# A change to a kernel

A Trainium2 kernel in raw Bass. Each change is traced through the code before it is run; then its result is given, and at the end why.

## The inputs

From the reference program:

~~~python
D_MODEL = 1024
BATCH = 1
SEQ = 256
DEPTH = 2
N_EVEN = (DEPTH + 1) // 2
N_ODD = DEPTH // 2
D_FF = 2816
NORM_EPS = 1e-6
ATTN_HEADS = 8
HEAD_DIM = 64
ATTN_WIDTH = ATTN_HEADS * HEAD_DIM
ROT_DIM = HEAD_DIM // 4
ROPE_THETA = 500000.0
MOBA_BLOCK = 256
MOBA_TOPK = 3
MOBA_Q_CHUNK = 32
LRU_WIDTH = 512
LRU_HEADS = 8
LRU_HEAD_DIM = LRU_WIDTH // LRU_HEADS
LRU_CONV = 4
LRU_C = 8.0
AB_IN = 3 * ATTN_WIDTH + 2 * LRU_WIDTH
AB_OUT = ATTN_WIDTH + LRU_WIDTH
SC_WIDTH = D_MODEL
SC_CONV = 3
D_MIX = D_MODEL
S5_WIDTH = D_MIX // 2
S5_GROUP_CH = 16
S5_GROUPS = S5_WIDTH // S5_GROUP_CH
S5_STATE = 64
S5_CHUNK = 128
GLA_WIDTH = D_MIX - S5_WIDTH
GLA_HEADS = 4
GLA_DK = GLA_WIDTH // 2
GLA_HEAD_K = GLA_DK // GLA_HEADS
GLA_HEAD_V = GLA_WIDTH // GLA_HEADS
GLA_GATE_RANK = 16
GLA_GATE_TAU = 16.0
GLA_CHUNK = 64
IN_SPLITS = (S5_WIDTH, S5_WIDTH + GLA_DK, S5_WIDTH + 2 * GLA_DK, S5_WIDTH + 2 * GLA_DK + GLA_WIDTH, S5_WIDTH + 2 * GLA_DK + 2 * GLA_WIDTH)
N_EXPERTS = 8
def setup_inputs(seed=0):
    out = dict(first_inputs(seed))
    for name, value in second_inputs(seed + 1).items():
        if name != "x":
            out[name + "_2"] = value
    return out
def setup_inputs(seed=0):
    import zlib
    import numpy as np
    out = dict(_drawn_inputs(seed))
    spreads = {}
    factors = {'lru_gate_a_b': 7.186,
     'lru_gate_x_b': 7.593,
     'mod_b_2': 3.749,
     's5_lam_re_2': 64.0,
     's5_lam_im_2': 29.344,
     's5_log_dt_2': 32.472,
     's5_b_re_2': 33.512,
     's5_b_im_2': 43.824,
     's5_c_re_2': 46.816,
     's5_c_im_2': 40.544,
     's5_b_glu_2': 51.32,
     'gla_b_alpha_2': 8.0,
     'gla_head_gain_2': 5.431,
     'moe_b_router_2': 4.804,
     'ln_ffn_b_2': 3.464}
    for name, (base, spread) in spreads.items():
        noise = np.random.default_rng([zlib.crc32(name.encode()), seed]).standard_normal(out[name].shape)
        drawn = base * np.exp(spread * noise) if base else spread * noise
        out[name] = jnp.asarray(drawn.astype(out[name].dtype))
    for name, factor in factors.items():
        out[name] = (out[name] * factor).astype(out[name].dtype)
    return out
~~~

## The kernel

This version passes the check below. Parts that the changes do not touch are left out, as marked.

~~~python
from contextlib import ExitStack
import numpy as np
import concourse.bass as bass
from concourse import mybir
F32 = mybir.dt.float32
F32R = mybir.dt.float32r
I32 = mybir.dt.int32
ALU = mybir.AluOpType
ACT = mybir.ActivationFunctionType
AX = mybir.AxisListType
P = 128
S = 256
NT = S // P
# ... lines 14 to 27 left out
SUBS = [("ffn", NF1), ("ab", 10), ("ffn", NF1), ("ffn", NF1), ("c", 11), ("ffn", NF1),
# ... lines 29 to 53 left out
        self.eng, self.sem, self.n, self.reg = eng, sem, 0, 0
    def link(self, ins):
        self.n += 1
        ins.then_inc(self.sem, 1)
        self.eng.wait_ge(self.sem, self.reg + self.n)
# ... lines 59 to 63 left out
def program(nc, A, out):
    with ExitStack() as ctx:
        def sb(name, shape, dt=F32):
            return ctx.enter_context(nc.sbuf_tensor(name, shape, dt))
        def sem(name):
            return ctx.enter_context(nc.semaphore(name))
# ... lines 70 to 85 left out
        small = sb("small", [P, 264])
        s5p = sb("s5p", [P, 27, 32])
# ... lines 88 to 90 left out
        scr = sb("scratch", [P, 16384])
        PA = ctx.enter_context(nc.psum_tensor("acc", [P, 4, 512], F32))
        PB = ctx.enter_context(nc.psum_tensor("work", [P, 4, 512], F32))
        def C(name, i=0, n=1):
            return col[:, COLS[name][0] + i:COLS[name][0] + i + n]
        def K(name):
            return cst[:, CONST[name][0]:CONST[name][0] + CONST[name][1]]
        ident = K("ident")
# ... lines 99 to 106 left out
        def view(at, n):
            return scr[:, at:at + n]
# ... lines 109 to 111 left out
        TMP = view(2048, 2048).rearrange("p (t d) -> p t d", t=NT)
        SG = [view(4096 + 256 * i, 256) for i in range(2)]
# ... lines 114 to 120 stand in the diff
        MW = [view(12288 + 1024 * i, 1024) for i in range(3)]
        QK = view(0, 2048).rearrange("p (k s) -> p k s", k=8)
# ... lines 123 to 133 left out
        UT = view(0, 1024).rearrange("p (k s) -> p k s", k=4)
# ... lines 135 to 138 left out
        AL, GJ = view(7680, 256), view(7936, 128)
        SC = ROW[:, 0:1536].rearrange("p (w h i) -> p w h i", w=3, h=4)
# ... lines 141 to 156 stand in the diff
        RAW_D = [raw_d[N0 % 2], raw_d[(N0 + 1) % 2], view(12288, 1024), view(13312, 1024)]
# ... lines 158 to 162 left out
        slot_share = small[:, 260:261]
# ... lines 164 to 167 left out
        place, share = (small[:, 220 + 20 * i:240 + 20 * i].rearrange("p (t e) -> p t e", t=NT) for i in range(2))
        most_members = s5i[0:1, NE:NE + 1]
        LATE_Y, LATE_T = JUNK, view(3072, S)
        cols_in, consts_in, router_in = (sem(n) for n in ("cols_in", "consts_in", "router_in"))
# ... lines 172 to 178 stand in the diff
        gu_used, d_used = sem("gu_used"), sem("d_used")
        dve_step, pool_step = sem("dve_step"), sem("pool_step")
        small_ready, c_act_done = sem("small_ready"), sem("c_act_done")
        par_exp, par_angle, par_trig, par_ready = (sem("par_" + n) for n in ("exp", "angle", "trig", "ready"))
        mod_in = [sem(f"mod_in{i}") for i in range(3)]
        mod_term, mod_sums, mod_cols, mod_copied = (sem("mod_" + n) for n in ("term", "sums", "cols", "copied"))
        silu_done, h_ready = sem("silu_done"), sem("h_ready")
        sq_done, root_done, x_done, mean_done = (sem(n) for n in ("sq_done", "root_done", "x_done", "mean_done"))
        x_first, gained, act_table = sem("x_first"), sem("gained"), sem("act_table")
        lncol_in = sem("lncol_in")
        y_first, ident_in, xt_raw = sem("y_first"), sem("ident_in"), sem("xt_raw")
        xn_done, xt_ps, xt_f, xt_h, xt_l = (sem(n) for n in ("xn_done", "xt_ps", "xt_f", "xt_h", "xt_l"))
        t_evac = sem("t_evac")
        mix_h, mix_l = sem("mix_h"), sem("mix_l")
        gt_ps = sem("gt_ps")
        a = {n: sem("ab_" + n) for n in (
            "v_sb", "rot", "roped", "scores", "masked", "nmax", "exp", "probs", "pT", "pT_sb", "av",
            "conv", "gates", "sig", "la", "ea", "neg", "root", "rec", "gelu")}
        c_x, c_y = sem("c_x_copied"), sem("c_y")
        g = {n: sem("gla_" + n) for n in (
# ... lines 199 to 204 stand in the diff
        d_landed4 = [d_landed[N0 % 2], d_landed[(N0 + 1) % 2], sem("d_landed2"), sem("d_landed3")]
        LANDED = [N0 // 2, (N0 + 1) // 2, 0, 0]
        moe_in = sem("moe_tables_in")
        moe_s = {n: sem("moe_" + n) for n in (
            "chosen", "ranks", "routed", "onehots", "gathered", "wT", "xg_f", "xg_h", "xg_l", "y", "scattered", "y_hi", "y_lo",
            "acc", "wT_sb", "hf", "hT", "hh", "gate", "base")}
        late = {n: sem("late_" + n) for n in ("gu_landed", "d_landed", "sum", "scattered", "added")}
# ... lines 212 to 223 left out
        UNIT_ORDER = {"ab": (0, (4, 5, 6, 0, 1, 2, 3, 9, 7, 8)), "mix2": (6, (9, 6, 8, 7))}
        MIXES = {"ab": 5, "c": 8, "mix2": 3}
        MSTART = [0]
        for kind, _ in SUBS:
            MSTART.append(MSTART[-1] + MIXES.get(kind, 0))
        MOD_AT = [0, 2, 3, 4]
        MOD_START = [START[b] for b in MOD_AT[0:3]] + [START[5]]
# ... lines 231 to 238 stand in the diff
            return (PA if n % 2 else PB)[:, i, 0:S]
        def turned(t, k):
            if t == 0:
                return PB[:, k // 4, (k % 4) * P:(k % 4 + 1) * P]
            bank = (PB[:, 2, :], PB[:, 3, :], PA[:, 0, :], PA[:, 1, :])[k // 2]
# ... lines 244 to 252 left out
        def _(sp):
            for t in range(NT):
                sp.dma_start(X[:, t, :], A["x"][t * P:(t + 1) * P, :]).then_inc(x_in[t], 16)
            sp.dma_start(cst[:, 0:P], A["consts"][:, 0:P]).then_inc(ident_in, 16)
            sp.dma_start(col[:, :], A["cols"]).then_inc(cols_in, 16)
            def load(n, dyn=0, at=None):
                k, at = n % 2, n if at is None else at
                ge(sp, gu_lo, n - 1, dyn)
                sp.dma_start(raw_gu[k][:, :], A["w_gu"][dyn + at]).then_inc(gu_landed[k], 16)
                ge(sp, d_lo, n - 1, dyn)
                sp.dma_start(raw_d[k][:, :], A["w_d"][dyn + at]).then_inc(d_landed[k], 16)
            load(0)
            sp.dma_start(cst[:, P:NCONST], A["consts"][:, P:NCONST]).then_inc(consts_in, 16)
# ... lines 266 to 317 left out
        def _(act):
# ... lines 319 to 450 left out
            def ab(b):
# ... lines 452 to 500 left out
                act.activation(VA, PA[:, 0:2, :], ACT.Copy).then_inc(a["v_sb"], 1)
# ... lines 502 to 513 left out
                for h in range(NH):
# ... lines 515 to 517 left out
                    act.activation(PT[h % 2], PB[:, 2, 0:3 * P], ACT.Copy).then_inc(a["pT_sb"], 1)
# ... lines 519 to 526 left out
            def cmix(b):
                U = START[b]
                for n in range(8):
                    hi(U + n + 1)
                    act.wait_ge(d_used, U + n + 1)
                    act.activation(CXT[n % 2], c_bank(n, 2), ACT.Copy).then_inc(c_x, 1)
# ... lines 533 to 536 left out
            def mix2(b):
                U, n = START[b], (b - SECOND) // 2
                def keep(i, dst, used, count, scale=1.0):
                    act.wait_ge(used, count)
# ... lines 541 to 547 stand in the diff
                hi(U + 1)
                if b > SECOND:
# ... lines 550 to 552 left out
                keep(2, KG[:, 0:S], d_used, U + 1)
# ... lines 554 to 559 stand in the diff
                act.wait_ge(g["zexp"], 2 * n + 1)
                act.activation(LT, LT, ACT.Ln, bias=ones).then_inc(g["zexp"], 1)
                decay(0)
                decay(1)
                act.wait_ge(d_used, U + 3)
                act.activation(VG, PA[:, 0:2, :], ACT.Copy).then_inc(g["vg_sb"], 1)
# ... lines 566 to 573 left out
                decay(7)
                act.wait_ge(gu_used, U + 5)
                act.activation(GO, PA[:, 2:4, :], ACT.Silu).then_inc(g["gout"], 1)
                keep_u(1, d_used, U + 5)
                hi(U + 6)
# ... lines 579 to 584 stand in the diff
                        ge(act, g["sq"], 8 * n + 4 * t + h)
# ... lines 586 to 593 left out
                act.wait_ge(s["ysum"], 4 * (n + 1))
                act.activation(YT, YT, ACT.Gelu_apprx_tanh).then_inc(s["gelu"], 1)
                act.wait_ge(s["gelu"], n + 1)
                act.activation(XH[:, 0:4, :], YT, ACT.Copy).then_inc(s["yh"], 1)
                hi(U + 8)
                for t in range(4):
                    act.wait_ge(gu_used if t < 2 else d_used, U + 8)
                    act.activation(GL[:, t, :], PB[:, t, 0:S], ACT.Sigmoid, bias=C("glu_b", 4 * n + t)).then_inc(s["sig"], 1)
# ... lines 602 to 608 left out
            def moe_hi_gu(i, dyn=0):
# ... lines 610 to 612 left out
                act.activation(wh_gu[n % 2][:, :, :, :].rearrange("p a k n -> p (a k n)"),
                               RAW_GU[k] if k > 1 else RAW_GU[k][:, :], ACT.Copy).then_inc(gu_hi, 1)
            def moe_hi_d(i, dyn):
# ... lines 616 to 618 left out
                act.activation(wh_d[n % 2][:, :], RAW_D[k] if k > 1 else RAW_D[k][:, :], ACT.Copy).then_inc(d_hi, 1)
# ... lines 620 to 719 left out
        def _(dve):
            chain = Chain(dve, dve_step)
            link = chain.link
            TT, TS, STT = dve.tensor_tensor, dve.tensor_scalar, dve.scalar_tensor_tensor
# ... lines 724 to 736 left out
                def q(i):
                    return s5p[:, i, :]
# ... lines 739 to 751 left out
            def parameters_done():
                def q(i):
                    return s5p[:, i, :]
# ... lines 755 to 770 left out
                link(TT(q(21), q(21), q(22), ALU.add))
# ... lines 772 to 777 stand in the diff
                link(TT(d_, d_, one_, ALU.add))
# ... lines 779 to 782 left out
                TS(lru_k, d_, -LRU_C, None, ALU.mult).then_inc(par_ready, 1)
            def modulation_copied(i):
                v = slice(24 * i, 24 * i + 24)
                dve.wait_ge(mod_cols, i + 1)
                TT(modT[:, v], PB[:, 2, 0:24], C("mod_b", 24 * i, 24), ALU.add).then_inc(mod_copied, 1)
# ... lines 788 to 803 left out
            def pre(b):
                if b < SECOND:
                    for t in range(NT):
                        rstd(t)
                        TS(RS_DIAG[t], ident, rs[:, t:t + 1], None, ALU.mult).then_inc(xn_done, 1)
# ... lines 809 to 1030 left out
            def mix2(b):
                U, n = START[b], (b - SECOND) // 2
                lo(U + 1)
# ... lines 1034 to 1049 stand in the diff
                link(last)
                STT(LT, BT, -1.0, BT, ALU.mult, ALU.max).then_inc(g["zabs"], 1)
                lo(U + 3)
                dve.wait_ge(g["zexp"], 2 * n + 2)
                link(STT(LT, BT, 0.0, LT, ALU.min, ALU.subtract))
# ... lines 1055 to 1062 left out
                def differences(j):
# ... lines 1064 to 1068 left out
                    TT(df[:, :, 1, :], bt[:, :, 1, :], ref, ALU.subtract).then_inc(g["diff"], 1)
                    TT(df[:, :, 0, :], ref, bt[:, :, 0, :], ALU.subtract).then_inc(g["diff"], 1)
# ... lines 1071 to 1075 left out
                def masked(j):
                    dve.wait_ge(g["scores"], 9 * n + j + 2)
                    if j >= 0:
                        dve.wait_ge(g["masked"], 9 * n + j + 1)
                    if j == 0:
                        dve.tensor_copy(SC[:, 2].rearrange("p h i -> p (h i)").rearrange("p (w x) -> p w x", w=2),
                                        PB[:, 2:4, 0:2 * P]).then_inc(g["masked"], 1)
# ... lines 1083 to 1091 left out
                    last.then_inc(g["masked"], 1)
# ... lines 1093 to 1096 left out
                for j in range(8):
# ... lines 1098 to 1100 left out
                        decayed(j + 1)
                    masked(j)
# ... lines 1103 to 1111 stand in the diff
                    dve.wait_ge(g["gained"], n + 1)
                    for t in range(NT):
                        for h in range(4):
                            v = slice(h * P, (h + 1) * P)
                            last = STT(OG[:, t, v], PB[:, t, v], grs[:, 4 * t + h:4 * t + h + 1], GO[:, t, v],
                                       ALU.mult, ALU.mult)
                    last.then_inc(g["og"], 1)
                    dve.wait_ge(g["og"], n + 1)
                def mixed_heads():
# ... lines 1121 to 1161 stand in the diff
                    dve.wait_ge(s["states"], R + 1)
# ... lines 1163 to 1170 stand in the diff
                dve.wait_ge(s["yh"], n + 1)
                TT(XL[:, 0:4, :], YT, XH[:, 0:4, :].bitcast(F32), ALU.subtract).then_inc(s["yl"], 1)
                lo(U + 8)
                dve.wait_ge(s["sig"], 4 * (n + 1))
                TT(GL, GL, YT, ALU.mult).then_inc(s["gated"], 1)
# ... lines 1176 to 1180 left out
            def moe(b):
                L, key, oh1, oh2, comb, tmp, bias, w8 = rt
                m1, m2, d, ed, w1, w2 = rt1
                def over(x):
                    return x.unsqueeze(2).broadcast_to([P, NT, NE])
# ... lines 1186 to 1201 left out
                TT(d, m2, m1, ALU.subtract).then_inc(route_d, 1)
# ... lines 1203 to 1259 left out
                    TT(ACC[:, t, :], ACC[:, t, :], tile2(PB[:, 2:4, :]), ALU.add).then_inc(moe_s["acc"], 1)
# ... lines 1261 to 1321 left out
                with dve.If(most > P):
# ... lines 1323 to 1325 left out
                    with dve.Fori(0, NE) as e:
# ... lines 1327 to 1331 left out
                        TT(XGL[0], XGF_K, XGH[0].bitcast(F32), ALU.subtract).then_inc(moe_s["xg_l"], 1)
                        with dve.Fori(0, NF2) as i:
# ... lines 1334 to 1336 left out
                            TT(wl, raw_gu[0][:, :], wh.bitcast(F32), ALU.subtract).then_inc(gu_lo, 1)
                            dve.wait_ge(d_hi, q + (U1 + 1))
                            TT(wl_d[0][:, :], raw_d[0][:, :], wh_d[0][:, :].bitcast(F32), ALU.subtract).then_inc(d_lo, 1)
# ... lines 1340 to 1342 left out
                            TT(HL[0][:, 0:P], PA[:, 2, 0:P], HH[0][:, 0:P].bitcast(F32), ALU.subtract).then_inc(h_ready, 1)
# ... lines 1344 to 1355 left out
            for b, (kind, nf) in enumerate(SUBS):
                pre(b)
# ... lines 1358 to 1363 stand in the diff
                    ab(b)
                elif kind == "c":
                    cmix(b)
                elif kind == "mix2":
                    mix2(b)
# ... lines 1369 to 1372 left out
        def _(pool):
# ... lines 1374 to 1376 left out
            def table(n):
                pw = s5p[:, 2:4, 16 * n:16 * n + 16]
                t0, t1 = s5p[:, 4, 16 * n:16 * n + 16], s5p[:, 5, 16 * n:16 * n + 16]
                pool.memset(E[:, 0, :, 0:1], 1.0)
# ... lines 1381 to 1388 stand in the diff
                        pr, pi = (pw[:, c, v].unsqueeze(2).broadcast_to([P, some, w]) for c in range(2))
                        et = ET[:, t * w:(t + some) * w].rearrange("p (t s) -> p t s", t=some)
                        re0, im0 = E[:, 0, v, 0:w], E[:, 1, v, 0:w]
                        re1, im1 = E[:, 0, v, w:2 * w], E[:, 1, v, w:2 * w]
                        TT(re1, re0, pr, ALU.mult)
                        link(TT(et, im0, pi, ALU.mult))
                        link(TT(re1, re1, et, ALU.subtract))
                        TT(im1, re0, pi, ALU.mult)
# ... lines 1397 to 1409 stand in the diff
                pool.wait_ge(xt_l, 4 * (MOD_AT[i] + 1))
                def load(n, dyn=0):
                    if i or n >= 3:
                        ge(pool, mod_term, 24 * i + n - 2, dyn)
                    pool.dma_start(MW[n % 3], A["w_mod"][dyn + (24 * i + n)]).then_inc(mod_in[n % 3], 16)
# ... lines 1415 to 1427 left out
                pool.memset(small[:, 7:8], 0.0).then_inc(mod_sums, 1)
            pool.dma_start(rt[6], A["router_b"]).then_inc(router_in, 16)
            pool.dma_start(rt[7], A["first"]).then_inc(router_in, 16)
            pool.dma_start(RW[:, :, :], A["router_w"]).then_inc(router_in, 16)
            for b, (kind, _) in enumerate(SUBS):
                if b < SECOND:
                    if b:
                        pool.wait_ge(x_done, b)
                    pool.dma_start(ROW[:, 0:D], A["norm_post"][b:b + 1, :].broadcast_to([P, D])).then_inc(gain_in, 16)
                    if b == 1:
                        for j, name in enumerate(("ln_g", "ln_b")):
                            pool.dma_start(lncol[:, j, :], A[name][0:3, :].rearrange("n (k p) -> p (n k)", p=P),
                                           allow_slow_non_contiguous=True).then_inc(lncol_in, 16)
                    if b == 0:
                        pool.dma_start(LGW, A["lru_gates"]).then_inc(lruw_in, 16)
                    if b in MOD_AT:
# ... lines 1444 to 1449 stand in the diff
                pool.wait_ge(x_done, b)
                if kind == "mix2":
# ... lines 1452 to 1469 stand in the diff
                        if r == 1:
# ... lines 1471 to 1486 stand in the diff
            def mm3(out_, w, m, start, stop):
# ... lines 1488 to 1520 left out
            def pre(b):
# ... lines 1522 to 1524 left out
                for t in range(NT):
                    if b == SECOND:
                        pe.wait_ge(x_done if t else x_first, b)
                    else:
                        pe.wait_ge(xn_done, 2 * (b if b < SECOND else b - 1) + t + 1)
                    if t and b and b - 1 in MOD_AT[0:3]:
                        pe.wait_ge(mod_copied, MOD_AT.index(b - 1) + 1)
                    for k in range(KD):
                        cols_k = slice(k * P, (k + 1) * P)
                        if b < SECOND:
                            last = pe.matmul(turned(t, k), X[:, t, cols_k], RS_DIAG[t], start=True, stop=True)
                        else:
# ... lines 1537 to 1542 stand in the diff
                for k in range(KD):
                    last = pe.matmul(PB[:, 2 + k // 4, (k % 4) * P:(k % 4 + 1) * P],
                                     modT[:, m + k:m + k + 1].broadcast_to([P, P]), ident, start=True, stop=True)
# ... lines 1546 to 1559 left out
            def ffn(n0, dyn, nf, f0, fdyn):
# ... lines 1561 to 1563 left out
                with pe.Fori(0, nf // 2 - 1) as j:
                    for r in (2, 3):
# ... lines 1566 to 1571 stand in the diff
                down(n0 + nf - 1, dyn, f0 + nf - 1, fdyn, False, True)
# ... lines 1573 to 1724 left out
            def mix2(b):
# ... lines 1726 to 1757 left out
                def level(j):
# ... lines 1759 to 1763 left out
                    if j:
                        pe.wait_ge(g["masked"], 9 * n + j)
# ... lines 1766 to 1790 left out
                stream(U, t_[0:3])
# ... lines 1792 to 1797 stand in the diff
                def row_of(k):
                    return lambda n_, part: row_block(n_, part, mix(k), k == 6, k == 2)
                def heads():
                    pe.wait_ge(g["masked"], 9 * (n + 1))
# ... lines 1802 to 1809 left out
                def heads_transposed():
                    pe.wait_ge(g["og"], n + 1)
                    for t in range(NT):
                        for k in range(4):
# ... lines 1814 to 1822 stand in the diff
                        pe.wait_ge(g["u_sb"], 4 * n + 4)
# ... lines 1824 to 1855 stand in the diff
                pe.wait_ge(s["ysum"], 4 * (n + 1))
                def glu(j):
                    def block_(n_, part):
                        wh, wl = (w.rearrange("p (k n) -> p k n", k=4) for w in flat(n_, part))
                        for c in range(2):
                            m = slice(c * P, (c + 1) * P)
# ... lines 1862 to 1876 left out
            def moe(b):
                fresh[0] = None
                for t in range(NT):
                    pe.wait_ge(xt_f, 4 * (b - SECOND) + (4 if t else 2))
                    if t:
                        pe.wait_ge(xt_raw, 2 * (b - SECOND + 1))
# ... lines 1883 to 2065 left out
def kernel(**inputs):
    import concourse.bacc as bacc
    from concourse.bass_utils import run_bass_kernel_spmd
    I = {k: np.asarray(v) for k, v in inputs.items()}
# ... lines 2070 to 2150 left out
    s5_b = np.zeros((2, 8, P, 2, 2, P), np.float32)
    s5_c = np.zeros((2, P, 2, 16, 32), np.float32)
    for l in range(2):
        for c, (nb, ncm) in enumerate((("s5_b_re_2", "s5_c_re_2"), ("s5_b_im_2", "s5_c_im_2"))):
            for gr in range(32):
                st, half_ = gr // 2, gr % 2
# ... lines 2157 to 2179 left out
~~~

## The check

Each version is built for the chip and then run in the instruction-level simulator with its race detector on. The run must end, and the outputs must be finite and agree with the reference within bounds. A version can fail by a data race, a semaphore race, a deadlock, NaN or inf, wrong values, a read of memory that it has not written, or a refusal by the build. The simulator fills memory that was never written with NaN and refuses most reads of bytes that still belong to an earlier tile.

## Change 1, to the kernel above

~~~diff
--- before.py
+++ after.py
@@ -114,7 +114,10 @@
         HF = [view(4608 + 256 * i, 256) for i in range(2)]
         ACC = view(5120, 2048).rearrange("p (t d) -> p t d", t=NT)
         JUNK = view(7168, 1024)
-        E = view(8192, 8192).rearrange("p (c t s) -> p c t s", c=2, t=16)
+        HALF = S // 2
+        E = view(8192, 4096).rearrange("p (c t s) -> p c t s", c=2, t=16)
+        DECAY = view(12288, 2048).rearrange("p (t s) -> p t s", t=16)
+        BTC, LB = (view(14336 + 1024 * i, 1024).rearrange("p (c k m) -> p c k m", c=2, k=4) for i in range(2))
         ET = view(5120, 2048)
         MACC = [[view(8192 + 1024 * p, 1024) for p in range(3)]] * 3 + \
                [[ROW[:, 1024:2048], ROW[:, 2048:3072], cst[:, CONST["amask"][0]:CONST["lmask"][0]]]]
@@ -141,16 +144,21 @@
         VG = ROW[:, 1536:2560].rearrange("p (t d) -> p t d", t=NT)
         HG = ROW[:, 2560:3072]
         GO = first_net.rearrange("p (t d) -> p t d", t=NT)
-        OG = view(6656, 1024).rearrange("p (t d) -> p t d", t=NT)
-        SBM = [view(1024 + 512 * i, 512).rearrange("p (c t m) -> p c t m", c=2, t=2) for i in range(2)]
-        CS = view(2048, 1536).rearrange("p (c t h) -> p c t h", c=3, t=16)
-        CRAW = view(3584, 1024).rearrange("p (c t h) -> p c t h", c=2, t=16)
-        CT = [view(4608 + 512 * i, 512).rearrange("p (t h) -> p t h", h=32) for i in range(2)]
-        W = view(3584, 1024).rearrange("p (c t s) -> p c t s", c=2, t=2)
-        PP = [view(4608 + 512 * i, 512) for i in range(4)]
+        OG = view(1024, 1024).rearrange("p (t d) -> p t d", t=NT)
+        CS = [view(2048 + 512 * i, 512).rearrange("p (t h) -> p t h", h=32) for i in range(4)]
+        LAM_ROWS = view(4096, 1024).rearrange("p (c x) -> p c x", c=2)
+        CRAW = view(4096, 1024).rearrange("p (c t h) -> p c t h", c=2, t=16)
+        B_T = view(4096, 1024).rearrange("p (c k m) -> p c k m", c=2, k=4)
+        LIFT = view(5120, 512)
+        CT = LIFT.rearrange("p (t h) -> p t h", h=32)
+        PICK = scr[0:64, 15360:16384].rearrange("p (c x) -> p c x", c=2)
+        LAM_T = s5p[0:64, 6:10, :].rearrange("p a b -> p (a b)")
+        K0 = view(7168, 512).rearrange("p (k m) -> p k m", k=4)
+        W = view(4096, 1024).rearrange("p (c t s) -> p c t s", c=2, t=4)
+        PP = [view(5120 + 512 * i, 512) for i in range(4)]
         TURNED = [[ROW[:, 512 * i:512 * i + 512] for i in range(4)],
                   [ROW[:, 2048:2560], HG, first_net[:, 0:512], first_net[:, 512:1024]]]
-        YT = view(6656, 1024).rearrange("p (k s) -> p k s", k=4)
+        YT = view(1024, 1024).rearrange("p (k s) -> p k s", k=4)
         GL = view(2048, 1024).rearrange("p (k s) -> p k s", k=4)
         N0, M0 = START[9], FSTART[9]
         RAW_GU = [raw_gu[N0 % 2], raw_gu[(N0 + 1) % 2], view(8192, 2048), view(10240, 2048)]
@@ -172,7 +180,7 @@
         x_in = [sem(f"x_in{t}") for t in range(NT)]
         gain_in, lruw_in, ln_in, headgain_in, alphaw_in = (
             sem(n) for n in ("gain_in", "lruw_in", "ln_in", "headgain_in", "alphaw_in"))
-        s5b_in, s5c_in = [sem(f"s5b_in{i}") for i in range(2)], sem("s5c_in")
+        s5b_in, s5c_in = sem("s5b_in"), sem("s5c_in")
         gu_landed = [sem(f"gu_landed{i}") for i in range(2)]
         d_landed = [sem(f"d_landed{i}") for i in range(2)]
         gu_hi, d_hi, gu_lo, d_lo = sem("gu_hi"), sem("d_hi"), sem("gu_lo"), sem("d_lo")
@@ -199,6 +207,7 @@
             "vg_sb", "u_sb", "z", "zabs", "zexp", "diff", "exp", "decayed", "scores", "masked", "o", "sq",
             "root", "gout", "gained", "og", "oT")}
         s = {n: sem("s5_" + n) for n in (
+            "lam_t", "lam_t_sb", "lam_rows", "lam_sb", "b_lifted", "c_lifted", "b_t", "b_t_sb", "k0", "k0_sb",
             "table", "bu", "bu_used", "states", "prod", "prod2", "y", "ysum", "gelu", "yh", "yl", "sig", "gated")}
         logits, route_d, route_e, out_done = (sem(n) for n in ("logits", "route_d", "route_e", "out_done"))
         gu_landed4 = [gu_landed[N0 % 2], gu_landed[(N0 + 1) % 2], sem("gu_landed2"), sem("gu_landed3")]
@@ -231,8 +240,8 @@
         SECOND = 6
         def s5_input(r, c):
             return PA[:, 2 * ((r + 1) % 2) + c, :]
-        def s5_output(t):
-            return PB[:, (t + 2) % 4, :]
+        def s5_output(k):
+            return PB[:, (k + 2) % 4, 0:S].rearrange("p (i c) -> p i c", i=2)
         def tile2(x):
             return x.rearrange("p a b -> p (a b)")
         def c_bank(n, i):
@@ -541,7 +550,8 @@
                     act.activation(dst, PB[:, i % 4, 0:S], ACT.Copy, scale=scale).then_inc(t_evac, 1)
                 def keep_u(t, used, count):
                     act.wait_ge(used, count)
-                    act.activation(UT[:, t, :], PA[:, t % 2, 0:S], ACT.Copy).then_inc(g["u_sb"], 1)
+                    act.activation(UT[:, t, :].rearrange("p (i c) -> p c i", i=2),
+                                   PA[:, t % 2, 0:S].rearrange("p (c i) -> p c i", i=2), ACT.Copy).then_inc(g["u_sb"], 1)
                 def decay(j):
                     act.wait_ge(g["diff"], 2 * (8 * n + j + 1))
                     act.activation(DF[j % 3], DF[j % 3], ACT.Exp, scale=1.0 / 16.0).then_inc(g["exp"], 1)
@@ -554,6 +564,8 @@
                 hi(U + 2)
                 keep(3, KG[:, S:2 * S], gu_used, U + 2)
                 keep(4, AL, gu_used, U + 2)
+                act.wait_ge(s["lam_rows"], n + 1)
+                act.activation(LAM_ROWS, PA[:, 2:4, :], ACT.Copy).then_inc(s["lam_sb"], 1)
                 hi(U + 3)
                 act.wait_ge(g["zabs"], n + 1)
                 act.activation(LT, LT, ACT.Exp, scale=-1.0).then_inc(g["zexp"], 1)
@@ -579,6 +591,10 @@
                 keep_u(2, gu_used, U + 6)
                 keep_u(3, d_used, U + 6)
                 hi_gu(U + 7)
+                act.wait_ge(s["b_t"], n + 1)
+                act.activation(B_T.rearrange("p c k m -> p c (k m)"), PB[:, 2:4, :], ACT.Copy).then_inc(s["b_t_sb"], 1)
+                act.wait_ge(s["k0"], n + 1)
+                act.activation(K0.rearrange("p k m -> p (k m)"), PB[:, 3, :], ACT.Copy).then_inc(s["k0_sb"], 1)
                 act.wait_ge(g["o"], n + 1)
                 for t in range(NT):
                     for h in range(4):
@@ -772,6 +788,9 @@
                 link(TT(q(23), q(23), q(24), ALU.subtract))
                 link(TT(q(25), q(21), q(20), ALU.mult))
                 link(TT(q(26), q(23), q(20), ALU.mult))
+                TT(q(22), q(14), q(14), ALU.mult)
+                TT(q(23), q(14), q(11), ALU.mult)
+                link(dve.tensor_copy(q(24), q(18)))
                 e_, w_, ln_, one_, d_ = lru_t
                 link(TS(d_, w_, -1.0, None, ALU.add))
                 link(TS(one_, d_, 0.0, None, ALU.is_equal))
@@ -1034,16 +1053,6 @@
                 if b > SECOND:
                     residual(b)
                 lo(U + 2)
-                dve.wait_ge(s["table"], n + 1)
-                dve.wait_ge(s5c_in, 16 * (n + 1))
-                cr, ci = (s5p[:, i, 16 * n:16 * n + 16].unsqueeze(2).broadcast_to([P, 16, 32]) for i in (25, 26))
-                TT(CT[0], CRAW[:, 0], cr, ALU.mult)
-                link(TT(CT[1], CRAW[:, 1], ci, ALU.mult))
-                TT(CS[:, 0], CT[0], CT[1], ALU.subtract)
-                link(TT(CS[:, 1], CT[1], CT[0], ALU.subtract))
-                TT(CT[0], CRAW[:, 0], ci, ALU.mult)
-                link(TT(CT[1], CRAW[:, 1], cr, ALU.mult))
-                link(STT(CS[:, 2], CT[0], -1.0, CT[1], ALU.mult, ALU.subtract))
                 dve.wait_ge(g["z"], n + 1)
                 for t in range(2):
                     last = TS(BT[:, t * S:(t + 1) * S], PB[:, 2 + t, 0:S], C("alpha_b", 2 * n + t), None, ALU.add)
@@ -1103,9 +1112,9 @@
                     if j in (0, 3, 6):
                         lo(U + 4 + j // 3)
                 def skip(t):
-                    dve.wait_ge(s["y"], 8 * n + 2 * t + 2)
-                    STT(YT[:, t, :], UT[:, t, :], C("s5_d", 4 * n + t), s5_output(t)[:, 0:S],
-                        ALU.mult, ALU.add).then_inc(s["ysum"], 1)
+                    dve.wait_ge(s["y"], 4 * n + t + 1)
+                    STT(YT[:, t, :].rearrange("p (c i) -> p i c", i=2), UT[:, t, :].rearrange("p (i c) -> p i c", i=2),
+                        C("s5_d", 4 * n + t), s5_output(t), ALU.mult, ALU.add).then_inc(s["ysum"], 1)
                 def gated_heads():
                     dve.wait_ge(g["root"], n + 1)
                     link(dve.reciprocal(grs, grs))
@@ -1121,41 +1130,43 @@
                     for t in range(NT):
                         tok = slice(t * P, (t + 1) * P)
                         mix_lo(ML[:, 4:8, tok], PB[:, t, :].rearrange("p (k s) -> p k s", k=4), MH[:, 4:8, tok])
-                PP3 = [x.rearrange("p (t s) -> p t s", t=2) for x in PP]
-                def table_pair(r):
-                    return E[:, 0, 2 * r:2 * r + 2, :], E[:, 1, 2 * r:2 * r + 2, :]
+                def table_group(r):
+                    return (E[:, c, 4 * r:4 * r + 4, :].rearrange("p t s -> p (t s)") for c in range(2))
+                W2 = [W[:, c].rearrange("p t s -> p (t s)") for c in range(2)]
                 def turn_in(r):
-                    R = 8 * n + r
-                    er, ei = table_pair(r)
-                    vr, vi = (s5_input(r, c).rearrange("p (t s) -> p t s", t=2) for c in range(2))
+                    R = 4 * n + r
+                    er, ei = table_group(r)
+                    vr, vi = (s5_input(r, c) for c in range(2))
                     dve.wait_ge(s["bu"], R + 1)
-                    TT(PP3[0], vr, er, ALU.mult)
-                    TT(PP3[1], vi, ei, ALU.mult)
-                    TT(PP3[2], vi, er, ALU.mult)
-                    TT(PP3[3], vr, ei, ALU.mult).then_inc(s["bu_used"], 1)
+                    TT(PP[0], vr, er, ALU.mult)
+                    TT(PP[1], vi, ei, ALU.mult)
+                    TT(PP[2], vi, er, ALU.mult)
+                    TT(PP[3], vr, ei, ALU.mult).then_inc(s["bu_used"], 1)
                 def turn_back(r):
-                    er, ei = table_pair(r)
+                    er, ei = table_group(r)
                     if r >= 2:
-                        dve.wait_ge(s["y"], 8 * n + r - 1)
-                    q = [x.rearrange("p (t s) -> p t s", t=2) for x in TURNED[r % 2]]
-                    TT(q[0], W[:, 0], er, ALU.mult)
-                    TT(q[1], W[:, 1], ei, ALU.mult).then_inc(s["prod"], 1)
+                        dve.wait_ge(s["y"], 4 * n + r - 1)
+                    q = TURNED[r % 2]
+                    TT(q[0], W2[0], er, ALU.mult)
+                    link(TT(q[1], W2[1], ei, ALU.mult))
+                    TT(q[0], q[0], q[1], ALU.subtract).then_inc(s["prod"], 1)
+                dve.wait_ge(s["table"], n + 1)
                 turn_in(0)
-                for r in range(8):
-                    R = 8 * n + r
+                for r in range(4):
+                    R = 4 * n + r
                     dve.wait_ge(s["bu_used"], R + 1)
                     if r:
                         dve.wait_ge(s["prod"], R)
                         dve.wait_ge(s["prod2"], R)
-                    TT(W[:, 0], PP3[0], PP3[1], ALU.add)
-                    link(TT(W[:, 1], PP3[2], PP3[3], ALU.subtract))
+                    if r == 0:
+                        dve.wait_ge(s["k0"], n + 1)
+                    TT(W2[0], PP[0], PP[1], ALU.add)
+                    link(TT(W2[1], PP[2], PP[3], ALU.subtract))
+                    decay = DECAY[:, 4 * r:4 * r + 4, :].rearrange("p t s -> p (t s)")
                     for c in range(2):
-                        for t in range(2):
-                            at = 16 * n + 2 * r + t
-                            last = dve.tensor_tensor_scan(W[:, c, t, :], s5p[:, 14, at:at + 1].broadcast_to([P, S]),
-                                                          W[:, c, t, :], 0.0, ALU.mult, ALU.add)
+                        last = dve.tensor_tensor_scan(W2[c], decay, W2[c], 0.0, ALU.mult, ALU.add)
                     last.then_inc(s["states"], 1)
-                    if r + 1 < 8:
+                    if r + 1 < 4:
                         turn_in(r + 1)
                     if r == 0:
                         gated_heads()
@@ -1163,8 +1174,9 @@
                     turn_back(r)
                     if r == 1:
                         mixed_heads()
-                    if r and r % 2 == 0:
-                        skip(r // 2 - 1)
+                    if r >= 2:
+                        skip(r - 2)
+                skip(2)
                 lo_gu(U + 7)
                 skip(3)
                 lo_d(U + 7)
@@ -1358,6 +1370,8 @@
                 if kind == "ffn":
                     ffn(START[b], 0, nf, FSTART[b], 0)
                     if b == SECOND - 1:
+                        dve.wait_ge(s["lam_t"], 1)
+                        dve.tensor_copy(LAM_T, PB[0:64, 3, 0:P]).then_inc(s["lam_t_sb"], 1)
                         modulation_copied(3)
                         modulation(3)
                 elif kind == "ab":
@@ -1381,8 +1395,15 @@
                 pool.memset(E[:, 1, :, 0:1], 0.0)
                 pool.tensor_copy(pw[:, 0], s5p[:, 11, 16 * n:16 * n + 16])
                 link(pool.tensor_copy(pw[:, 1], s5p[:, 10, 16 * n:16 * n + 16]))
+                def doubled():
+                    TT(t0, pw[:, 0], pw[:, 0], ALU.mult)
+                    link(TT(t1, pw[:, 1], pw[:, 1], ALU.mult))
+                    link(TT(pw[:, 1], pw[:, 0], pw[:, 1], ALU.mult))
+                    TT(pw[:, 0], t0, t1, ALU.subtract)
+                    link(TT(pw[:, 1], pw[:, 1], pw[:, 1], ALU.add))
+                doubled()
                 w = 1
-                while w < S:
+                while w < HALF:
                     some = min(16, 512 // w)
                     for t in range(0, 16, some):
                         v = slice(t, t + some)
@@ -1397,13 +1418,55 @@
                         link(TT(et, im0, pr, ALU.mult))
                         link(TT(im1, im1, et, ALU.add))
                     w *= 2
-                    if w < S:
-                        TT(t0, pw[:, 0], pw[:, 0], ALU.mult)
-                        link(TT(t1, pw[:, 1], pw[:, 1], ALU.mult))
-                        link(TT(pw[:, 1], pw[:, 0], pw[:, 1], ALU.mult))
-                        TT(pw[:, 0], t0, t1, ALU.subtract)
-                        link(TT(pw[:, 1], pw[:, 1], pw[:, 1], ALU.add))
+                    if w < HALF:
+                        doubled()
+                pool.memset(DECAY[:, :, 0:1], 0.0)
+                pool.tensor_copy(DECAY[:, :, 1:HALF],
+                                 s5p[:, 22, 16 * n:16 * n + 16].unsqueeze(2).broadcast_to([P, 16, HALF - 1]))
+                for c in range(2):
+                    at = 32 * c + 16 * n
+                    pool.tensor_copy(PICK[:, c].rearrange("p (t h) -> p t h", h=32),
+                                     ident[0:64, at:at + 16].unsqueeze(2).broadcast_to([64, 16, 32]))
                 pool.memset(small[:, 6:7], 0.0).then_inc(s["table"], 1)
+            def s5_loads(n):
+                for q in range(4):
+                    for c in range(2):
+                        pool.dma_start(BTC[32 * q:32 * q + 32, c, :, :],
+                                       A["s5_b"][n, q // 2:8:2, 32 * q:32 * q + 32, c, q % 2, :]
+                                       .rearrange("k h m -> h k m")).then_inc(s5b_in, 16)
+            def outputs_lifted(n):
+                def over(i):
+                    return s5p[:, i, 16 * n:16 * n + 16].unsqueeze(2).broadcast_to([P, 16, 32])
+                pool.wait_ge(s5c_in, 16 * (n + 1))
+                cr, ci, lr, li = over(25), over(26), over(23), over(24)
+                TT(CT, CRAW[:, 0], cr, ALU.mult)
+                link(TT(CS[0], CRAW[:, 1], ci, ALU.mult))
+                link(TT(CS[0], CT, CS[0], ALU.subtract))
+                TT(CT, CRAW[:, 0], ci, ALU.mult)
+                link(TT(CS[1], CRAW[:, 1], cr, ALU.mult))
+                link(TT(CS[1], CT, CS[1], ALU.add))
+                link(pool.tensor_scalar(CS[1], CS[1], -1.0, None, ALU.mult))
+                TT(CT, CS[0], lr, ALU.mult)
+                link(TT(CS[2], CS[1], li, ALU.mult))
+                link(TT(CS[2], CT, CS[2], ALU.add))
+                TT(CT, CS[1], lr, ALU.mult)
+                link(TT(CS[3], CS[0], li, ALU.mult))
+                TT(CS[3], CT, CS[3], ALU.subtract).then_inc(s["c_lifted"], 1)
+            def inputs_lifted(n):
+                pool.wait_ge(s5b_in, 128 * (n + 1))
+                pool.wait_ge(s["lam_sb"], n + 1)
+                b_, l_ = ([x.rearrange("p k m -> p (k m)") for x in (BTC[:, 0], BTC[:, 1])],
+                          [x.rearrange("p k m -> p (k m)") for x in (LB[:, 0], LB[:, 1])])
+                lr, li = LAM_ROWS[:, 0], LAM_ROWS[:, 1]
+                TT(LIFT, lr, b_[0], ALU.mult)
+                link(TT(l_[0], li, b_[1], ALU.mult))
+                link(TT(l_[0], LIFT, l_[0], ALU.subtract))
+                TT(LIFT, lr, b_[1], ALU.mult)
+                link(TT(l_[1], li, b_[0], ALU.mult))
+                last = TT(l_[1], LIFT, l_[1], ALU.add)
+                link(last)
+                pool.memset(small[:, 6:7], 0.0).then_inc(s["b_lifted"], 1)
+                pool.dma_start(CRAW, A["s5_c"][n]).then_inc(s5c_in, 16)
             def modulation(i):
                 if i == 0:
                     pool.wait_ge(c_act_done, 1)
@@ -1444,6 +1507,7 @@
                         modulation(MOD_AT.index(b))
                     if b == 5:
                         pool.wait_ge(par_ready, 1)
+                        s5_loads(0)
                         table(0)
                     continue
                 n = (b - SECOND) // 2
@@ -1452,18 +1516,14 @@
                     pool.dma_start(HG, A["head_gain"][n:n + 1, :].broadcast_to([P, 512])).then_inc(headgain_in, 16)
                     pool.dma_start(wau[:, :], A["w_alpha"][n]).then_inc(alphaw_in, 16)
                     pool.wait_ge(xt_l, 4 * (b + 1))
-                    pool.dma_start(CRAW, A["s5_c"][n]).then_inc(s5c_in, 16)
+                    inputs_lifted(n)
+                    outputs_lifted(n)
                     pool.wait_ge(g["gout"], n + 1)
                     pool.wait_ge(headgain_in, 16 * (n + 1))
                     TT(GO, GO, HG.unsqueeze(1).broadcast_to([P, NT, 512]), ALU.mult).then_inc(g["gained"], 1)
                     pool.wait_ge(g["decayed"], 8 * (n + 1))
-                    for r in range(2):
-                        pool.dma_start(SBM[r], A["s5_b"][n, r]).then_inc(s5b_in[r], 16)
-                    for r in range(8):
-                        R = 8 * n + r
-                        if r + 2 < 8:
-                            pool.wait_ge(s["bu"], R + 1)
-                            pool.dma_start(SBM[r % 2], A["s5_b"][n, r + 2]).then_inc(s5b_in[r % 2], 16)
+                    for r in range(4):
+                        R = 4 * n + r
                         pool.wait_ge(s["states"], R + 1)
                         if r == 0:
                             pool.wait_ge(g["o"], n + 1)
@@ -1471,16 +1531,20 @@
                             pool.wait_ge(g["og"], n + 1)
                         if r >= 2:
                             pool.wait_ge(s["y"], R - 1)
-                        q = [x.rearrange("p (t s) -> p t s", t=2) for x in TURNED[r % 2]]
-                        TT(q[2], W[:, 1], E[:, 0, 2 * r:2 * r + 2, :], ALU.mult)
-                        TT(q[3], W[:, 0], E[:, 1, 2 * r:2 * r + 2, :], ALU.mult).then_inc(s["prod2"], 1)
-                    pool.wait_ge(s["y"], 8 * (n + 1))
+                        q = TURNED[r % 2]
+                        er, ei = (E[:, c, 4 * r:4 * r + 4, :].rearrange("p t s -> p (t s)") for c in range(2))
+                        wr, wi = (W[:, c].rearrange("p t s -> p (t s)") for c in range(2))
+                        TT(q[2], wi, er, ALU.mult)
+                        link(TT(q[3], wr, ei, ALU.mult))
+                        TT(q[2], q[2], q[3], ALU.add).then_inc(s["prod2"], 1)
+                    pool.wait_ge(s["y"], 4 * (n + 1))
                 if kind == "moe":
                     pool.dma_start(EARLIER, A["earlier"]).then_inc(moe_in, 16)
                     pool.dma_start(SLOT, A["slot"]).then_inc(moe_in, 16)
                 pool.dma_start(ROW[:, D:2 * D], A["ln_g"][b - SECOND:b - SECOND + 1, :].broadcast_to([P, D])).then_inc(ln_in, 16)
                 pool.dma_start(ROW[:, 2 * D:3 * D], A["ln_b"][b - SECOND:b - SECOND + 1, :].broadcast_to([P, D])).then_inc(ln_in, 16)
                 if b == SECOND + 1:
+                    s5_loads(1)
                     table(1)
         @block.tensor
         def _(pe):
@@ -1537,6 +1601,16 @@
                             last = pe.transpose(turned(t, k), src[:, t, cols_k], ident)
                         if k % 4 == 3 or (t and k % 2):
                             last.then_inc(xt_ps, 1)
+                if SUBS[b][0] == "mix2":
+                    n = (b - SECOND) // 2
+                    pe.wait_ge(s["lam_t_sb"], 1)
+                    pe.wait_ge(s["table"], n + 1)
+                    for c in range(2):
+                        for k in range(4):
+                            last = pe.matmul(PA[:, 2 + c, k * P:(k + 1) * P],
+                                             PICK[:, c, k * P:(k + 1) * P], LAM_T,
+                                             start=True, stop=True)
+                    last.then_inc(s["lam_rows"], 1)
                 fresh[0] = b
             def gate_rows(b):
                 m = 48 * ((b - SECOND) // 2) + 24 * (b % 2) + 16
@@ -1566,6 +1640,9 @@
                         gate_up(n0 + r, dyn + j * 2)
                         down(n0 + r - 1, dyn + j * 2, f0 + r - 1, fdyn + j * 2, False, False)
                 if n0 == MOD_START[3]:
+                    pe.wait_ge(par_ready, 1)
+                    pe.transpose(PB[0:64, 3, 0:P], s5p[:, 23:25, :].rearrange("p a b -> p (a b)"),
+                                 ident).then_inc(s["lam_t"], 1)
                     mod_columns(3)
                 if n0 == START[SECOND + 1]:
                     gate_rows(SECOND + 1)
@@ -1792,6 +1869,7 @@
                 stream(U + 1, [t_[3], t_[4], v[0]])
                 alpha()
                 stream(U + 2, v[1:4], (-1, None, None))
+                pe.wait_ge(s["lam_sb"], n + 1)
                 stream(U + 3, go[0:3], (0, 1, 2))
                 stream(U + 4, [go[3], u_[0], u_[1]], (3, 4, 5))
                 stream(U + 5, [u_[2], None, u_[3]], (6, None, 7))
@@ -1814,9 +1892,9 @@
                             last = pe.transpose(PB[:, t, k * P:(k + 1) * P], OG[:, t, k * P:(k + 1) * P], ident)
                         last.then_inc(g["oT"], 1)
                 def bu(r):
-                    R = 8 * n + r
-                    pe.wait_ge(s5b_in[r % 2], 16 * (4 * n + r // 2 + 1))
+                    R = 4 * n + r
                     if r == 0:
+                        pe.wait_ge(s["b_lifted"], n + 1)
                         pe.wait_ge(g["gout"], n + 1)
                         pe.wait_ge(g["u_sb"], 4 * n + 1)
                     elif r == 1:
@@ -1824,32 +1902,58 @@
                     else:
                         pe.wait_ge(s["bu_used"], R - 1)
                     for c in range(2):
-                        for t in range(2):
-                            last = pe.matmul(s5_input(r, c)[:, t * S:(t + 1) * S], SBM[r % 2][:, c, t, :],
-                                             UT[:, r // 2, :], start=True, stop=True)
+                        for q in range(4):
+                            rows_ = slice(32 * q, 32 * q + 32)
+                            o = s5_input(r, c)[:, q * HALF:(q + 1) * HALF]
+                            pe.matmul(o, LB[rows_, c, r, :], UT[rows_, r, 0:HALF], start=True, stop=False)
+                            last = pe.matmul(o, BTC[rows_, c, r, :], UT[rows_, r, HALF:S], start=False, stop=True)
                     last.then_inc(s["bu"], 1)
+                def direct():
+                    pe.wait_ge(g["masked"], 9 * n + 8)
+                    for c in range(2):
+                        for k in range(4):
+                            last = pe.transpose(PB[:, 2 + c, k * P:(k + 1) * P], BTC[:, c, k, :], ident)
+                    last.then_inc(s["b_t"], 1)
+                def direct_products():
+                    pe.wait_ge(s["b_t_sb"], n + 1)
+                    pe.wait_ge(s["c_lifted"], n + 1)
+                    for k in range(4):
+                        for c in range(2):
+                            last = pe.matmul(PB[:, 3, k * P:(k + 1) * P], B_T[:, c, k, :],
+                                             CS[c][:, 4 * k:4 * k + 4, :].rearrange("p t h -> p (t h)"),
+                                             start=c == 0, stop=c == 1)
+                    last.then_inc(s["k0"], 1)
+                def outputs(r, c):
+                    for q in range(4):
+                        rows_, st = slice(32 * q, 32 * q + 32), 4 * r + q
+                        o = s5_output(r)
+                        x = TURNED[r % 2][2 * c][:, q * HALF:(q + 1) * HALF]
+                        if c == 0:
+                            pe.matmul(o[rows_, 0, :], K0[rows_, r, rows_], UT[rows_, r, 0:HALF], start=True, stop=False)
+                        pe.matmul(o[rows_, 0, 1:HALF], CS[2 + c][:, st, :], x[:, 0:HALF - 1], start=False, stop=c == 1)
+                        last = pe.matmul(o[rows_, 1, :], CS[c][:, st, :], x, start=c == 0, stop=c == 1)
+                    return last
                 bu(0)
+                direct()
+                bu(1)
+                direct_products()
                 heads()
-                bu(1)
                 heads_transposed()
+                pe.wait_ge(s["k0_sb"], n + 1)
                 r_ = [row_of(k) for k in (6, 7, 4, 5, 3, 0, 1, 2)]
-                for r in range(8):
-                    if r + 2 < 8:
+                for r in range(4):
+                    if r + 2 < 4:
                         bu(r + 2)
-                    if r == 7:
+                    if r == 3:
                         pe.wait_ge(gu_lo, U + 7)
-                        pe.wait_ge(s["bu_used"], 8 * (n + 1))
+                        pe.wait_ge(s["bu_used"], 4 * (n + 1))
                         r_[0](U + 6, 0).then_inc(gu_used, 1)
-                    if r == 4:
+                    if r == 2:
                         pe.wait_ge(mix_l, MSTART[b] + 2)
-                    pe.wait_ge(s["prod"], 8 * n + r + 1)
-                    pe.wait_ge(s["prod2"], 8 * n + r + 1)
-                    for t in range(2):
-                        st = 2 * r + t
-                        o = s5_output(r // 2)[32 * (st % 4):32 * (st % 4) + 32, 0:S]
-                        for i, c in enumerate((0, 1, 2, 2)):
-                            last = pe.matmul(o, CS[:, c, st, :], TURNED[r % 2][i][:, t * S:(t + 1) * S], start=i == 0, stop=i == 3)
-                    last.then_inc(s["y"], 1)
+                    pe.wait_ge(s["prod"], 4 * n + r + 1)
+                    outputs(r, 0)
+                    pe.wait_ge(s["prod2"], 4 * n + r + 1)
+                    outputs(r, 1).then_inc(s["y"], 1)
                 pe.wait_ge(d_lo, U + 7)
                 r_[1](U + 6, 2).then_inc(d_used, 1)
                 pe.wait_ge(s["yl"], n + 1)
~~~

### Trace

1. Hunks in order.
   - Views: `E` shrinks to 4096 words at 8192. `DECAY` 12288–14336, `BTC` 14336–15360, `LB` 15360–16384 are new.
   - Views: `OG`/`YT` move to 1024, `CS` becomes four views over 2048–4096, `LAM_ROWS`/`CRAW`/`B_T`/`W` share 4096–5120, `LIFT`/`CT` 5120–5632, `PP` 5120–7168, `K0` 7168–7680, `PICK` on `LB`, `LAM_T` on s5p rows 6–9.
   - Semaphores: one `s5b_in`, ten new `s5_` names.
   - `s5_output(k)` is now 256 columns of PB bank (k+2)%4, seen as `i c` with i=2.
   - ACT: `keep_u` splits even and odd tokens; copies to `LAM_ROWS`, `B_T`, `K0`.
   - DVE: q(22), q(23), q(24) rewritten; the C lift removed; `skip` counts 4 per n; the scan runs over 512 columns in 4 rounds; `LAM_T` copy.
   - Pool: doubled table, `DECAY`, `PICK`, `s5_loads`, lifts, 4 rounds.
   - PE: lambda rows, `lam_t` transpose, a `lam_sb` wait, `bu`, `direct`, `direct_products`, `outputs`.

2. Does the new memory collide? `MW[2]` is exactly 14336–15360, the bytes of `BTC`. The old `E` covered them too, and `table(0)` wrote them on Pool at the same point in b=5. `s5_loads(0)` stands after the same `par_ready` wait and after `modulation(3)` in Pool order; the lines that wait for the last `mod_term` are left out. For n=1 the loads follow `pool.wait_ge(s["y"], 4 * (n + 1))`, and y is incremented after every PE read of `BTC` and `LB`.

3. `PICK` lies on `LB`. Pool writes it before `table`, PE reads it after `pe.wait_ge(s["table"], n + 1)`, and Pool overwrites it only after `pool.wait_ge(s["lam_sb"], n + 1)`, which ACT raises after `lam_rows`. The overlap is ordered.

4. `CS` moves from DVE to Pool and covers 2048–4096, where `TMP` lies. Could it overtake `residual(b)` at b=8? The Pool lift stands after `pool.wait_ge(x_done, b)`, and at b=8 it is `residual(b)` on DVE that brings `x_done` to 8, after the last use of `TMP`. That wait orders it, insofar as the helpers are printed.

5. The 4096 region is used in the order `LAM_ROWS` (ACT), Pool reads, `CRAW` DMA after `link(last)`, Pool reads before `c_lifted`, then `B_T`, then `W`. ACT writes `B_T` after `b_t` only: is that after the `CRAW` reads? ACT's printed wait is `b_t`. Pool raises `gained` after the lifts, but ACT does not visibly wait for it. PE's `direct` follows `bu(0)`, which waits `b_lifted` (before the `CRAW` DMA), `gout` and `u_sb`; `masked` at 9n+8 comes from DVE. No printed edge leads from `c_lifted` to the `B_T` copy: PE waits `c_lifted` only in `direct_products`, after `b_t`. An unordered pair is therefore possible: the `CRAW` DMA and its Pool reads against the ACT copy into the same 1024 words. Left-out lines in the ACT or PE stretches could close it. In time, the two lifts are 19 512-column Pool operations and one DMA, while GLA streaming goes through four more units, so the values would probably be right, yet a race detector goes by edges.

6. Is there an indirect edge? `pool.wait_ge(g["gout"])` orders Pool after ACT, the wrong way round. `gained` is waited by DVE in `gated_heads`, after `turn_in(1)`. `decayed(j)` is left out; the wait `g["decayed"]`, 8(n+1), on Pool again points toward Pool. Whether `decayed` or anything else on DVE, ACT or PE waits on a Pool step is not printed. This stays a possible fault, not a demonstrated one.

7. `table`: `doubled()` before w=1 makes the step 2θ, columns run to 128, and ET's largest span is 1024 words. `DECAY` is 0 at column 0 of each tile and |λ|² after it, so one 512-column scan restarts at 128, 256 and 384. q(22) and q(23) are written before the linked copy into q(24), and `par_ready` follows. What q(18) holds is left out.

8. `s5_loads`: state tile 4k+q has r = 2k+q//2 and t = q%2, which is the slice `q//2:8:2`; shapes are [32,4,128] on both sides. Eight DMAs give 128 per n, the full count waited. `lam_rows`: partition 32q+h, block k, gets λ of tile 4k+q, matching `BTC`.

9. `bu(r)`: K=32 operands start at partition 32q, outputs are four column blocks of one bank. q=0 and q=1 are different row tiles writing one bank. The Trainium skill's PSUM page says different row tiles may not access one bank at the same time and that software must keep them apart. Here nothing but queue order does. On the chip this is a hazard; whether the simulator models it is not known. For the accumulate bits each q is start then stop, back to back, so the next q's start clears nothing still open.

10. `outputs`, r=0, q=0, with `o = s5_output(0)` = PB bank 2, columns 0–255, partitions 0–31:
   - c=0: `K0` matmul to `o[rows_, 0, :]`, columns 0–127, `start=True, stop=False`: bits set there.
   - c=0: `CS[2]` to columns 1–127, `start=False`: added.
   - c=0: `CS[0]` to `o[rows_, 1, :]`, columns 128–255, `start=c == 0`, so start is True.
   - c=1: `CS[3]` to columns 1–127, `start=False, stop=c == 1`.
   Does the third matmul disturb the first group? The PSUM page states that a start clears the written bits of the whole 2 KiB bank on each quadrant written, not merely the columns written. Columns 0–127 of quadrant 0 lose their bits while their group is still open.

11. At c=1 the `CS[3]` product therefore meets clear bits in columns 1–127 and overwrites. The direct term (`K0`) and the real-state term (`CS[2]`) are lost for even positions 1–127; column 0 keeps `K0`. The odd half is sound, since its own start set its bits and `CS[1]` adds. q=1..3 clear only their own quadrants, each in the same way. r=3 does the same in PB bank (3+2)%4 = 1. No line between c=0 and c=1 restores the bits: only the `prod2` wait stands there.

12. Is the loss visible? `skip` adds `s5_output(t)` to the D term, and YT goes through Gelu and the gated unit into the mix. Almost half the tokens of all 512 S5 channels miss most of their S5 output in both mix2 blocks, with C and B scaled up by factors of 33 to 47. The data stay finite and were written, so neither NaN nor an unwritten read arises.

13. Progress: PE order `bu(0)`, `direct`, `bu(1)`, `direct_products`, `heads` waits only on earlier ACT, Pool and DVE work; DVE's `k0` wait at r=0 comes after PE's step that needs only `c_lifted` and `b_t_sb`. The counts 4n+r+1 for `bu`, `states`, `prod` and `y` agree. No cycle is seen.

14. Ranking: the cleared bits in `outputs` are certain on every schedule and, by the PSUM page, change numbers on the chip without an error. The `B_T`/`CRAW` pair and the row tiles of `bu` are possible faults that unseen lines or the simulator's scope may close. The forecast is finite wrong values.

Verdict before the run: it gives wrong values (chance of passing: 4 in 100).

### Result

The version failed with a data race.

~~~text
PsumBankConflict: PSUM bank conflict (core 0): PE WRITE(acc) and the earlier PE WRITE(acc) both use PSUM bank 2, partitions 0-31, and nothing orders them: the earlier instruction is PE instruction #7161 and engine PE is only synchronized with PE instructions through #7095. PSUM collision: two Tensor Engine matmuls from different row tiles (stationary operands at SBUF partitions 0 and 32, tiling mode 32x128) write the same PSUM bank quadrant (partitions 0-127 and 0-127) without ordering. The PE array runs different row tiles of one tiling mode concurrently; on trn2 this is NRT error 1004 (PSUM_COLLISION) at 4 or more fp32 columns per matmul and silently wrong sums at 1-2 columns.
Prior Instruction I-11577 :  PE Matmult out=[dt.float32@acc_set+1024:[[2048, 128], [1, 128]]] in=[dt.float32@scratch_set+128:[[16384, 32], [1, 128]], dt.float32@scratch_set+14336:[[16384, 32], [1, 128]]] start_tensor_calc=False stop_tensor_calc=True tile_size=(32, 128) tile_position=(0, 0) 
Current Instruction I-11578 :  PE Matmult out=[dt.float32@acc_set+1152:[[2048, 128], [1, 128]]] in=[dt.float32@scratch_set+524288:[[16384, 32], [1, 128]], dt.float32@scratch_set+539648:[[16384, 32], [1, 128]]] start_tensor_calc=True stop_tensor_calc=False tile_size=(32, 128) tile_position=(32, 0) 
~~~

## Trying a fix

Step 9 found the reported fault: in `bu`, q=0 (I-11577, tile position (0, 0)) and q=1 (I-11578, tile position (32, 0)) write PA bank 2 with only queue order between them. A repair must complete one row tile before the next; three completion waits per `bu` keep the printed bank layout. Steps 5 and 10 are mended too: `bu(0)` waits `c_lifted`, and the odd half loses its start.

~~~diff
--- before.py
+++ after.py
@@ -209,5 +209,5 @@
         s = {n: sem("s5_" + n) for n in (
             "lam_t", "lam_t_sb", "lam_rows", "lam_sb", "b_lifted", "c_lifted", "b_t", "b_t_sb", "k0", "k0_sb",
-            "table", "bu", "bu_used", "states", "prod", "prod2", "y", "ysum", "gelu", "yh", "yl", "sig", "gated")}
+            "table", "bu", "bu_row", "bu_used", "states", "prod", "prod2", "y", "ysum", "gelu", "yh", "yl", "sig", "gated")}
         logits, route_d, route_e, out_done = (sem(n) for n in ("logits", "route_d", "route_e", "out_done"))
         gu_landed4 = [gu_landed[N0 % 2], gu_landed[(N0 + 1) % 2], sem("gu_landed2"), sem("gu_landed3")]
@@ -1896,4 +1896,5 @@
                     if r == 0:
                         pe.wait_ge(s["b_lifted"], n + 1)
+                        pe.wait_ge(s["c_lifted"], n + 1)
                         pe.wait_ge(g["gout"], n + 1)
                         pe.wait_ge(g["u_sb"], 4 * n + 1)
@@ -1902,10 +1903,14 @@
                     else:
                         pe.wait_ge(s["bu_used"], R - 1)
-                    for c in range(2):
-                        for q in range(4):
-                            rows_ = slice(32 * q, 32 * q + 32)
+                    for q in range(4):
+                        rows_ = slice(32 * q, 32 * q + 32)
+                        if q:
+                            pe.wait_ge(s["bu_row"], 3 * R + q)
+                        for c in range(2):
                             o = s5_input(r, c)[:, q * HALF:(q + 1) * HALF]
                             pe.matmul(o, LB[rows_, c, r, :], UT[rows_, r, 0:HALF], start=True, stop=False)
                             last = pe.matmul(o, BTC[rows_, c, r, :], UT[rows_, r, HALF:S], start=False, stop=True)
+                        if q < 3:
+                            last.then_inc(s["bu_row"], 1)
                     last.then_inc(s["bu"], 1)
                 def direct():
@@ -1932,5 +1937,5 @@
                             pe.matmul(o[rows_, 0, :], K0[rows_, r, rows_], UT[rows_, r, 0:HALF], start=True, stop=False)
                         pe.matmul(o[rows_, 0, 1:HALF], CS[2 + c][:, st, :], x[:, 0:HALF - 1], start=False, stop=c == 1)
-                        last = pe.matmul(o[rows_, 1, :], CS[c][:, st, :], x, start=c == 0, stop=c == 1)
+                        last = pe.matmul(o[rows_, 1, :], CS[c][:, st, :], x, start=False, stop=c == 1)
                     return last
                 bu(0)
~~~

Each `bu` raises `bu_row` three times, so the waits at 3R+q match over both blocks, and PE waits only on its own issued work. The `K0` start clears the whole bank in its quadrant, so the odd half's first product overwrites and the even sums survive. `c_lifted` needs nothing after `bu(0)` in the printed Pool code. One more semaphore and slots whose definitions are left out remain as risks, as does a second race hidden so far in block 8. Chance of passing: 72 in 100.

The patched version stopped with an error in the simulator.

~~~text
RuntimeError: I-11693: start=False matmul into work outside an open accumulation group in that PSUM bank (none started, already stopped, or the data belongs to another group): missing start=True?
~~~

### A second try, on top of the first

The row-tile fault no longer shows; the first patch fell short in `outputs`. I-11693 is a `start=False` matmul into `work`, which is PB, outside an open group; the whole message is printed. With every start in `bu` kept, the likely writer is the odd half, where the first patch made `CS[0]` a `start=False` product into `o[rows_, 1, :]`, columns that the `K0` group, columns 0 to 127, never opened. Putting its start back where it stood would again clear the bits of the unfinished even half, since a start reaches the whole bank in its quadrant. A repair must give each half its own start and finish one before the other begins. So both `prod` and `prod2` are awaited, then per q come `K0`, `CS[2]`, `CS[3]`, and only then `CS[0]` with a start and `CS[1]`.

~~~diff
--- before.py
+++ after.py
@@ -1929,13 +1929,14 @@
                                              start=c == 0, stop=c == 1)
                     last.then_inc(s["k0"], 1)
-                def outputs(r, c):
+                def outputs(r):
                     for q in range(4):
                         rows_, st = slice(32 * q, 32 * q + 32), 4 * r + q
                         o = s5_output(r)
-                        x = TURNED[r % 2][2 * c][:, q * HALF:(q + 1) * HALF]
-                        if c == 0:
-                            pe.matmul(o[rows_, 0, :], K0[rows_, r, rows_], UT[rows_, r, 0:HALF], start=True, stop=False)
-                        pe.matmul(o[rows_, 0, 1:HALF], CS[2 + c][:, st, :], x[:, 0:HALF - 1], start=False, stop=c == 1)
-                        last = pe.matmul(o[rows_, 1, :], CS[c][:, st, :], x, start=False, stop=c == 1)
+                        x = [TURNED[r % 2][2 * c][:, q * HALF:(q + 1) * HALF] for c in range(2)]
+                        pe.matmul(o[rows_, 0, :], K0[rows_, r, rows_], UT[rows_, r, 0:HALF], start=True, stop=False)
+                        for c in range(2):
+                            pe.matmul(o[rows_, 0, 1:HALF], CS[2 + c][:, st, :], x[c][:, 0:HALF - 1], start=False, stop=c == 1)
+                        for c in range(2):
+                            last = pe.matmul(o[rows_, 1, :], CS[c][:, st, :], x[c], start=c == 0, stop=c == 1)
                     return last
                 bu(0)
@@ -1957,7 +1958,6 @@
                         pe.wait_ge(mix_l, MSTART[b] + 2)
                     pe.wait_ge(s["prod"], 4 * n + r + 1)
-                    outputs(r, 0)
                     pe.wait_ge(s["prod2"], 4 * n + r + 1)
-                    outputs(r, 1).then_inc(s["y"], 1)
+                    outputs(r).then_inc(s["y"], 1)
                 pe.wait_ge(d_lo, U + 7)
                 r_[1](U + 6, 2).then_inc(d_used, 1)
~~~

In each quadrant the even sum is complete before the odd start clears the bits, and clearing leaves its data in place; every `start=False` product now lies inside the group just opened. Neither `prod` nor `prod2` of a round waits on that round's `y`, so waiting for both first makes no cycle. The risks are column 0, whose `K0` product gets no stop of its own, and a race in the left-out views or in the second block. Chance of passing: 73 in 100.

The patched version passed the check.

The patched version passed and was not run on a chip. It cures the row-tile fault; the `c_lifted` wait and the regrouping in `outputs` were not tested alone. The real products no longer run before `prod2`, an overlap given up. The first try's "must complete one row tile before the next" is too strict: row tiles that write different banks or quadrants need no such wait. The second try names `CS[0]` as the likely writer, but the message does not print the operands of I-11693; `CS[1]`, which comes after the stop on `CS[3]`, fits it. Nor must each half have its own start: one start by `K0` keeps both sums on trn2, as shown below.

## Why change 1 failed

The Trainium skill's PSUM page decides the first fault: different row tiles may not write one bank × quadrant at once, and software must order them. Before the change `bu` used whole K=128 operands, so it had one row tile. A chip would be harmed: the page measured error 1004 at four or more fp32 columns, and each matmul has 128.

The second stop lies, by inference, in `outputs`; the message does not say which product is I-11693 or which of its three cases applies. In the first patch `K0` starts with `stop=False`, so `CS[0]` with `start=False` met an open group in its bank and quadrant, though one whose products name other columns. At c=1 `CS[3]` carries `stop=c == 1`, and the `CS[1]` product follows with `start=False` in the same bank and quadrant, which would fit "already stopped". Change 1 had that same order of `CS[3]` and `CS[1]`, so if this was the stop, the first patch only uncovered it; if it was `CS[0]`, the first patch made it by taking its start away. In this kernel the simulator wants each `start=False` product inside an open group. On trn2 the stop flag has no effect by the PSUM page, so this order of flags would have kept the sums there. The last patch gives each half its own start and stop.

The trace in hindsight. Step 9 found the pair and quoted the rule, then set it aside: "whether the simulator models it is not known". The check lists a data race, and the PSUM page calls this an error and gives its threshold. Step 14 ranked it "possible" below `outputs`, although `bu(0)` comes earlier in PE order and nothing on any schedule separates its row tiles.

Steps 10 and 11 describe a second fault that the PSUM page supports; its wrong values were not run. In the patched version each even half is complete before the odd half's start clears the bits.

Step 5's `CRAW`/`B_T` pair is closed there too: `bu(0)` waits `c_lifted`, and `b_t`, for which ACT waits, comes later on PE.

No step compared `PP[0]` with `LIFT`/`CT`, both at 5120. Directly before writing it DVE waited only `table` and `bu`, and no printed wait held it back until Pool's `outputs_lifted` was done with `CT`. The same `c_lifted` wait orders this pair through `bu`.

To carry over. When matmuls use operands of fewer than 128 partitions at several start partitions, check whether outputs of different row tiles of one tiling mode share a PSUM bank and quadrant, and look for a completion wait or an explicit drain between them; TensorE queue order does not serve. Where two sums share a bank and quadrant, follow the start and stop flags product by product.
